# Two transformer layers: forgetting attention, then gated linear and dilated attention, MLPs

A Trainium2 kernel in raw Bass, and a series of changes to it. Each change is traced through the code, then its result is given.

The kernel runs two transformer layers over 256 tokens of width 2048, with the large weight matrices streamed from DRAM in 788 units of eight 128 × 128 blocks. The sync queue loads the units into a ring of four `raw` slots; for each unit the scalar engine writes the high part `whi` and the vector engine the remainder `wlo`, three units ahead of the tensor engine that multiplies them. Projections accumulate in PSUM banks; the vector engine takes them out with the norm scale applied or adds them to the residual, while the scalar engine does squares, exponentials and copies for the heads. Layer 0 has 16 softmax heads with forget gates, and layer 1 has four gated linear heads and eight dilated softmax heads. Every order between queues comes from explicit semaphores such as `raw_landed`, `hi_ready`, `lo_ready`, `unit_used` and `chunk_out`.

## The inputs

The reference program's inputs, by name, type and shape:

~~~text
x: float32 [1, 256, 2048]
positions: int32 [1, 256]
mix_norm: float32 [1, 2048]
ffn_norm: float32 [1, 2048]
fox_w_in: float32 [1, 2048, 6160]
fox_b_f: float32 [1, 16]
fox_q_gain: float32 [1, 128]
fox_k_gain: float32 [1, 128]
fox_w_out: float32 [1, 2048, 2048]
mla_w_in: float32 [0, 2048, 1088]
mla_q_a_gain: float32 [0, 512]
mla_kv_a_gain: float32 [0, 512]
mla_w_q_b: float32 [0, 512, 3072]
mla_w_kv_b: float32 [0, 512, 4096]
mla_q_gain: float32 [0, 192]
mla_k_gain: float32 [0, 192]
mla_w_out: float32 [0, 2048, 2048]
sb_w_in: float32 [0, 2048, 6144]
sb_q_gain: float32 [0, 128]
sb_k_gain: float32 [0, 128]
sb_w_out: float32 [0, 2048, 2048]
sgu_w_in: float32 [0, 2048, 4096]
sgu_v_gain: float32 [0, 2048]
sgu_w_s: float32 [0, 16, 128, 128]
sgu_b_s: float32 [0, 16, 128]
sgu_w_out: float32 [0, 2048, 2048]
ffn_w_up: float32 [1, 2048, 11264]
ffn_conv_w: float32 [1, 3, 11264]
ffn_conv_b: float32 [1, 11264]
ffn_w_down: float32 [1, 5632, 2048]
norm1_g_2: float32 [1, 2048]
w_in_2: float32 [1, 2048, 6160]
gla_gate_w2_2: float32 [1, 16, 512]
gla_gate_b_2: float32 [1, 512]
gla_onorm_g_2: float32 [1, 256]
q_norm_g_2: float32 [1, 128]
k_norm_g_2: float32 [1, 128]
rel_bias_2: float32 [32, 8]
w_out_2: float32 [1, 2048, 2048]
norm2_g_2: float32 [1, 2048]
w_gate_2: float32 [1, 2048, 5632]
w_up_2: float32 [1, 2048, 5632]
w_down_2: float32 [1, 5632, 2048]
~~~

## The kernel

This version passes the check below. Parts that the changes do not touch are left out, as marked.

~~~python
from contextlib import ExitStack
import numpy as np
import concourse.bass as bass
from concourse import mybir
F32 = mybir.dt.float32
F32R = mybir.dt.float32r
BF16 = mybir.dt.bfloat16
I32 = mybir.dt.int32
ALU = mybir.AluOpType
ACT = mybir.ActivationFunctionType
AX_X = mybir.AxisListType.X
P = 128
S = 256
D = 2048
KC = D // P
FF = 5632
FC = FF // P
EPS = 1e-6
BLOCKS = 8
UW = BLOCKS * P
RING = 4
AHEAD = 3
FOX_HEADS = 16
GLA_HEADS = 4
DIL_HEADS = 8
GLA_DV = 256
GLA_CHUNK = 64
GLA_TAU = 16.0
HEAD_UNITS = 6
GLA_UNITS = 12
REL_BUCKETS = 32
REL_MAX_DIST = 2048
DIL_PATTERNS = ((128, 1), (512, 4), (2048, 16))
NEG_INF = -1e30
TOEPLITZ = 384
IN_CHUNKS = 49
U_IN = 2 * IN_CHUNKS
U_OUT = 2 * KC
U_UP = 4 * FC
U_DOWN = KC * FC // BLOCKS
U_LAYER = U_IN + U_OUT + U_UP + U_DOWN
UNITS = 2 * U_LAYER
C_LAYER = IN_CHUNKS + KC + 2 * FC + KC
COL = {}
# ... lines 45 to 48 left out
VECTORS = sum(n for _, n in COL.values())
class Pos:
    def __init__(self, base, per=0, i=0):
        self.base, self.per, self.i = base, per, i
    def unit(self, k):
        return self.base + k + self.per * self.i
    def slot(self, k):
        return (self.base + k) % RING
    def lap(self, k):
        return (self.base + k) // RING + self.per // RING * self.i
def build(nc, wstream, xt, vectors, identity, dist_onehot, rel_bias, gate_w2, scan_keep, gla_mask, fox_mask, out):
    with ExitStack() as ctx:
        def sb(name, shape, dt=F32):
            return ctx.enter_context(nc.sbuf_tensor(name, shape, dt))
        def sem(name):
            return ctx.enter_context(nc.semaphore(name))
# ... lines 65 to 89 left out
        def place(start):
            at = [start]
            def put(name, shape, dt=F32):
                t = nc.alloc_sbuf_tensor_at(name, shape, dt, offset=at[0])
                at[0] += int(np.prod(shape[1:])) * 4
                assert at[0] <= nc.sbuf_usable_end, (name, at[0])
                return t
            return put, at
# ... lines 98 to 108 left out
        ln_qk = put("ln_qk", [P, 2, S])
        rstd_qk = put("rstd_qk", [P, 2, S])
        v_t = put("v_t", [P, S])
        v_tok = put("v_tok", [P, 2, P])
        biased = put("biased", [P, 3 * P])
        probs = put("probs", [P, 3 * P])
        probs_t = put("probs_t", [P, 3 * P])
        head_o = put("head_o", [P, S])
        stat = put("stat", [P, 2, 4])
        at_gla = at_att[0]
        put, _ = place(at_gla)
        f_z, f_negabs, f_exp, f_ln, f_neg, f_cum, f_one = (put(f"f_{i}", [P, S]) for i in range(7))
        mask_sb = put("mask_sb", [P, P])
        dist_sb = put("dist_sb", [REL_BUCKETS + 1, TOEPLITZ])
        rel_sb = put("rel_sb", [REL_BUCKETS + 1, DIL_HEADS])
        dist_bias = put("dist_bias", [DIL_HEADS, TOEPLITZ])
        put, at_tab = place(at_tables)
        toeplitz = put("toeplitz", [P, DIL_HEADS, S])
        eb = put("eb", [P, GLA_HEADS, S])
        enb = put("enb", [P, GLA_HEADS, S])
        assert at_tab[0] <= at_tables + FOX_HEADS * S * 4
        put, _ = place(at_gla)
        g_q, g_k = put("g_q", [P, S]), put("g_k", [P, S])
        g_qt, g_kt, g_kd = put("g_qt", [P, S]), put("g_kt", [P, S]), put("g_kd", [P, S])
        g_v = put("g_v", [P, 2, S])
# ... lines 134 to 143 left out
        g_mask = put("g_mask", [P, GLA_CHUNK], I32)
        w2_sb = put("w2_sb", [16, GLA_HEADS * P])
        put, at_z = place(at_tables + FOX_HEADS * S * 4)
        ga = put("ga", [16, S])
# ... lines 148 to 152 left out
        dist_dram = nc.dram_tensor("dist_scratch", [DIL_HEADS, P, TOEPLITZ], F32)
        decay_dram = nc.dram_tensor("decay_scratch", [FOX_HEADS, S], F32)
        def bank(name):
            return ctx.enter_context(nc.psum_tensor(name, [P, 512], F32))
# ... lines 157 to 183 left out
        def column(name, c=0):
            return vec[:, bass.ds(COL[name][0] + c, 1)]
# ... lines 186 to 199 left out
        UNIT_DIL = L1.unit_heads + GLA_HEADS * GLA_UNITS
        CHUNK_DIL = L1.chunk_heads + GLA_HEADS * 6
        class Heads:
            def __init__(self, kind, n, unit0, chunk0, count0, mix0):
                self.kind, self.n, self.unit0, self.chunk0, self.count0, self.mix0 = kind, n, unit0, chunk0, count0, mix0
            def pos(self, i):
                return Pos(self.unit0, 2 * HEAD_UNITS, i)
        FOX = Heads("fox", FOX_HEADS, L0.unit_heads, L0.chunk_heads, 0, 0)
        DIL = Heads("dil", DIL_HEADS, UNIT_DIL, CHUNK_DIL, FOX_HEADS, 2 * GLA_HEADS)
# ... lines 209 to 211 left out
            def load(u, slot):
                sp.dma_start(raw[slot][:, :], wstream[u, :, :]).then_inc(raw_landed[slot], 16)
            sp.dma_start(xres[:, :, :], xt).then_inc(x_landed, 16)
            for u in range(RING):
                load(u, u)
            with sp.Fori(1, UNITS // RING) as lap:
                for slot in range(RING):
                    sp.wait_ge(lo_ready, RING * lap + slot - RING + 1)
                    load(RING * lap + slot, slot)
            sp.wait_ge(out_stored, 16 * KC)
        @block.gpsimd
        def _(pool):
            def bring(dst, src, done):
                pool.dma_start(dst, src).then_inc(done, 16)
            bring(vec[:, :], vectors, consts_landed)
            bring(ident[:, :], identity, consts_landed)
            bring(mask_sb[:, :], fox_mask, consts_landed)
            bring(dist_sb[:, :], dist_onehot, consts_landed)
            bring(rel_sb[0:REL_BUCKETS, :], rel_bias, consts_landed)
            pool.wait_ge(bias_out, 1)
            bring(dist_dram[:, :, :], dist_bias[:, :].rearrange("h (a w) -> h a w", a=1).to_broadcast([DIL_HEADS, P, TOEPLITZ]),
                  bias_stored)
            pool.wait_ge(decay_out, 1)
            bring(decay_dram[:, :], f_cum[0:FOX_HEADS, :], decay_stored)
            pool.wait_ge(decay_stored, 16)
            bring(decay_row[:, :, :], bass.AP(decay_dram, 0, [[0, P], [S, FOX_HEADS], [1, S]]), decay_landed)
            pool.wait_ge(bias_stored, 16)
            pool.wait_ge(unit_used, L1.unit_in)
            bring(w2_sb[:, :], gate_w2, tables_landed)
            bring(g_mask[:, :], gla_mask, tables_landed)
            bring(g_keep[:, :], scan_keep, tables_landed)
            for h in range(DIL_HEADS):
                bring(toeplitz[:, h, :], bass.AP(dist_dram, (h * P * TOEPLITZ) + P - 1, [[TOEPLITZ - 1, P], [1, S]]), tables_landed)
        @block.tensor
        def _(pe):
            def unit(pos, k, blocks, x_hi, x_lo):
# ... lines 248 to 258 left out
                mm.then_inc(unit_used, 1)
            def half(pos, k, bank_no, part, x_hi, x_lo, late=None):
                late = late or {}
                unit(pos, k, [(bank_no, 8 * part + j, part == 0 and j == 0, part == 1 and j == 7, late.get(8 * part + j))
                              for j in range(BLOCKS)], x_hi, x_lo)
            def whole(pos, k, bank_no, chunk):
                pe.wait_ge(chunk_out, chunk - 2)
                half(pos, k, bank_no, 0, xs_hi, xs_lo)
                half(pos, k + 1, bank_no, 1, xs_hi, xs_lo)
            def norm_mean(n):
# ... lines 269 to 271 left out
                elif n:
                    pe.wait_ge(rstd_ready, n)
                pe.matmul(b_mean[:, 0:S], mean_d[:, :], sq_sum[:, :], start=True, stop=True).then_inc(mean_ready, 1)
            def head_mean(h):
                pe.wait_ge(qk_sq, 2 * h + 2)
                pe.matmul(b_mean[:, :], mean_h[:, :], sq_qk[:, :, :].rearrange("p a s -> p (a s)"),
                          start=True, stop=True).then_inc(qk_mean, 1)
            def head_scores(h, kind):
                pe.wait_ge(qk_ready, 2 * h + 2)
# ... lines 281 to 290 left out
            def head_turn(h):
                pe.wait_ge(probs_ready, 2 * h + 2)
                for part, col in ((0, 0), (1, P), (2, 2 * P)):
                    mm = pe.transpose(b_turn[:, col:col + P], probs[:, part * P:(part + 1) * P], ident[:, :])
                mm.then_inc(probs_turned, 1)
            def head_values(h, means):
# ... lines 297 to 299 left out
                pe.matmul(b_mean[:, P:S], v_tok[:, 0, :], probs_t[:, P:S], start=True, stop=False)
                pe.matmul(b_mean[:, P:S], v_tok[:, 1, :], probs_t[:, S:3 * P], start=False, stop=True).then_inc(head_ready, 1)
            def head(run, pos, h, k0, lag):
                n = run.count0 + h
                chunk = run.chunk0 + 3 * h
# ... lines 305 to 321 left out
            def gla_intra(g):
                pe.wait_ge(g_qk_ready, g + 1)
                for n in range(4):
                    r = GLA_CHUNK * (n % 2)
                    c = slice(GLA_CHUNK * n, GLA_CHUNK * (n + 1))
                    mm = pe.matmul(b_score[r:r + GLA_CHUNK, GLA_CHUNK * (n // 2):GLA_CHUNK * (n // 2 + 1)],
                                   g_kt[:, c], g_qt[:, c], start=True, stop=True)
                for t in range(2):
                    mm = pe.transpose(b_turn[:, t * P:(t + 1) * P], g_kd[:, t * P:(t + 1) * P], ident[:, :])
                mm.then_inc(g_intra, 1)
            def gla_turn_v(g, lag):
                pe.wait_ge(chunk_out, L1.chunk_heads + 6 * g + 4)
                if lag:
                    pe.wait_ge(g_gated, g)
                for t in range(2):
                    for c in range(2):
                        mm = pe.transpose(b_val[:, t * GLA_DV + c * P:t * GLA_DV + (c + 1) * P],
                                          g_v[:, c, t * P:(t + 1) * P], ident[:, :])
                mm.then_inc(g_vturned, 1)
            def gla_chunk_states(g):
                pe.wait_ge(g_v_ready, g + 1)
                pe.wait_ge(g_kd_ready, g + 1)
                pe.wait_ge(g_intra_ready, g + 1)
                for n in range(3):
                    r = GLA_CHUNK * (n % 2)
                    o = b_turn[:, 0:GLA_DV] if n == 1 else b_score[:, GLA_DV * (n // 2):GLA_DV * (n // 2 + 1)]
                    mm = pe.matmul(o, g_kdtok[r:r + GLA_CHUNK, n // 2, :], g_vtok[r:r + GLA_CHUNK, n // 2, :],
                                   start=True, stop=True)
                mm.then_inc(g_cs, 1)
            def gla_outputs(g):
                pe.wait_ge(g_states, 3 * g + 3)
                for n in (1, 2, 3, 0):
                    r = GLA_CHUNK * (n % 2)
                    rows = slice(r, r + GLA_CHUNK)
                    o = b_mean[rows, GLA_DV * (n // 2):GLA_DV * (n // 2 + 1)]
                    if n:
                        pe.matmul(o, g_qt[:, GLA_CHUNK * n:GLA_CHUNK * (n + 1)], g_state[:, n - 1, :], start=True, stop=False)
                    mm = pe.matmul(o, g_attn[rows, n // 2, :], g_vtok[rows, n // 2, :], start=n == 0, stop=True)
                mm.then_inc(g_out, 1)
            def gla_turn_out(g):
                pe.wait_ge(g_on_ready, 2 * g + 2)
                for c in range(2):
                    for t in range(2):
                        mm = pe.transpose(b_val[:, c * S + t * P:c * S + (t + 1) * P], g_on[:, t, c * P:(c + 1) * P], ident[:, :])
                mm.then_inc(g_turned, 1)
            def gla_head(g, pos):
                chunk = L1.chunk_heads + 6 * g
                after = {0: lambda: gla_outputs(g - 1), 2: lambda: gla_turn_out(g - 1),
                         7: lambda: gla_intra(g), 9: lambda: gla_turn_v(g, True), 10: lambda: gla_chunk_states(g)}
                for c in range(6):
                    pe.wait_ge(chunk_out, chunk + c - 2)
                    for part in range(2):
                        half(pos, 2 * c + part, 1 + c % 3, part, xs_hi, xs_lo)
                        after.get(2 * c + part, lambda: None)()
            def project(layer, run):
                last = run.count0 + run.n - 1
                between = {0: (lambda: head_values(last - 1, last + 1), lambda: head_scores(last, run.kind)),
                           2: (lambda: head_turn(last),), 3: (lambda: pe.wait_ge(head_copied, last), lambda: head_values(last, last + 1))}
                def group(pos, i, tail):
                    for part in range(2):
                        for c in range(4):
# ... lines 383 to 385 left out
                            if tail and part == 0 and c == 0:
                                late = {0: (mix_ready, run.count0 + run.n - 2)}
                                if layer.n:
                                    pe.wait_ge(g_mixed, GLA_HEADS)
                            if tail and part == 1 and c == 0:
                                late = {KC - 2: (mix_ready, run.count0 + run.n - 1), KC - 1: (mix_ready, run.count0 + run.n)}
# ... lines 392 to 398 left out
            def up(layer):
                norm = 2 * layer.n + 1
                def pairs(pos, i, first):
                    for j in range(2):
                        for part in range(2):
                            for c in range(2):
                                if part == 0:
                                    pe.wait_ge(chunk_out, layer.chunk_up + 4 * i + 2 * j + c - 3)
                                late = {}
                                if first and j == 0 and c == 0:
                                    late = {8 * part + m: (xs_ready, KC * norm + 8 * part + m + 1) for m in (0, 7)}
                                    if part == 0:
                                        late = {0: (xs_ready, KC * norm + 8)}
                                half(pos, 4 * j + 2 * part + c, 2 * j + c, part, xs_hi, xs_lo, late)
                                if first and j == 0 and part == 0 and c == 1:
                                    norm_mean(norm)
                pairs(Pos(layer.unit_up), 0, True)
                with pe.Fori(1, FC // 2) as i:
                    pairs(Pos(layer.unit_up, 8, i), i, False)
            def down(layer):
                with pe.Fori(0, 2) as i:
                    pos = Pos(layer.unit_down, U_DOWN // 2, i)
                    pe.wait_ge(hid_split, FC * (layer.n + 1))
                    for k in range(U_DOWN // 2):
                        blocks = []
                        for b in range(BLOCKS * k, BLOCKS * (k + 1)):
                            c, kc = divmod(b, FC)
                            if kc == 0:
                                pe.wait_ge(chunk_out, layer.chunk_down + 8 * i + c - 3)
                            blocks.append((c % 4, kc, kc == 0, kc == FC - 1, None))
                        unit(pos, k, blocks, hid_hi, hid_lo)
            pe.wait_ge(consts_landed, 16 * 5)
            pe.wait_ge(setup_done, 1)
            pe.matmul(b_score[0:DIL_HEADS, 0:TOEPLITZ], rel_sb[:, :], dist_sb[:, :], start=True, stop=True).then_inc(bias_made, 1)
            for part in range(2):
                half(Pos(0), part, 0, part, xs_hi, xs_lo, {8 * part + j: (xs_ready, 8 * part + j + 1) for j in range(BLOCKS)})
            norm_mean(0)
            for j in range(2):
                chunk = FOX.chunk0 + 3 * j
                for c, (k, bank_no) in enumerate(((0, 1), (2, 2), (4, 3))):
# ... lines 439 to 444 left out
                    if c == 0 and j:
                        head_scores(j - 1, "fox")
                pe.wait_ge(qk_rstd, j) if j else pe.wait_ge(rstd_ready, 1)
                head_mean(j)
            with pe.Fori(1, FOX_HEADS // 2) as i:
# ... lines 450 to 459 left out
            def gates():
                pe.wait_ge(tables_landed, 16 * (3 + DIL_HEADS))
                pe.wait_ge(chunk_out, L1.chunk_in + 1)
                for g in range(GLA_HEADS):
                    o = (b_score, b_turn)[g // 2][:, (g % 2) * S:(g % 2 + 1) * S]
                    mm = pe.matmul(o, w2_sb[:, g * P:(g + 1) * P], ga[:, :], start=True, stop=True)
                mm.then_inc(gate_pre, 1)
            for c in range(6):
                pe.wait_ge(chunk_out, L1.chunk_heads + c - 2)
                for part in range(2):
# ... lines 470 to 477 left out
                    if k == 10:
                        gla_chunk_states(0)
            with pe.Fori(1, GLA_HEADS) as g:
                gla_head(g, Pos(L1.unit_heads, GLA_UNITS, g))
            for j in range(2):
                chunk = DIL.chunk0 + 3 * j
                n = DIL.count0 + j
                for c in range(3):
                    pe.wait_ge(chunk_out, chunk + c - 2)
                    for part in range(2):
                        k = 2 * c + part
                        half(Pos(DIL.unit0), HEAD_UNITS * j + k, 1 + c, part, xs_hi, xs_lo)
                        if not j and k == 0:
                            gla_outputs(GLA_HEADS - 1)
                        if not j and k == 2:
                            gla_turn_out(GLA_HEADS - 1)
                        if j and k == 1:
                            head_scores(n - 1, "dil")
                        if j and k == 4:
                            head_turn(n - 1)
                pe.wait_ge(qk_rstd, n) if j else pe.wait_ge(g_on_ready, 2 * GLA_HEADS)
                head_mean(n)
            with pe.Fori(1, DIL_HEADS // 2) as i:
                for j in range(2):
                    head(DIL, DIL.pos(i), 2 * i + j, HEAD_UNITS * j, 2)
            project(L1, DIL)
# ... lines 504 to 506 left out
        def _(act):
            def split_hi(pos, k):
                k += AHEAD
                slot = pos.slot(k)
                act.wait_ge(raw_landed[slot], 16 * pos.lap(k) + 16)
                if pos.per or pos.base + k >= RING:
                    act.wait_ge(unit_used, pos.unit(k) - RING + 1)
                act.activation(whi[slot][:, :], raw[slot][:, :], ACT.Copy).then_inc(hi_ready, 1)
            def residual(n, c, chunk):
                act.wait_ge(chunk_out, chunk + 1)
                act.activation(xs_hi[:, c, :], xres[:, c, :], ACT.Copy, scale=column(f"norm{n}", c)).then_inc(xs_hi_ready, 1)
                act.activation(sq_x[:, slot2(c), :], xres[:, c, :], ACT.Square).then_inc(sq_ready, 1)
            def slot2(c):
                return c % 2 if isinstance(c, int) else c.static % 2
# ... lines 521 to 525 left out
            def square(n, which, chunk):
                act.wait_ge(chunk_out, chunk + 1)
                act.activation(sq_qk[:, which, :], qk[:, which, :], ACT.Square).then_inc(qk_sq, 1)
# ... lines 529 to 533 left out
            def copy_v(n):
                act.wait_ge(v_turned, n + 1)
                act.activation(v_tok[:, :, :].rearrange("p a s -> p (a s)"), b_val[:, 0:S], ACT.Copy).then_inc(v_ready, 1)
# ... lines 537 to 541 left out
            def copy_probs_t(n):
                act.wait_ge(probs_turned, n + 1)
                act.activation(probs_t[:, :], b_turn[:, 0:3 * P], ACT.Copy).then_inc(probs_t_ready, 1)
            def head_hi(n, at):
                act.wait_ge(head_copied, n + 1)
                act.activation(mix_hi[:, at, :], head_o[:, :], ACT.Copy).then_inc(mix_hi_ready, 1)
            def head_step(run, n, at, s, chunk, lag, own=True):
                if s == 0 and lag >= 1:
                    head_rstd(n - 1)
# ... lines 551 to 561 left out
            def tail_step(run, s):
                n = run.count0 + run.n
                at = run.mix0 + run.n
                if s == 0:
                    head_rstd(n - 1)
                if s == 1:
                    head_hi(n - 2, at - 2)
                    copy_v(n - 1)
                    exps(n - 1)
                if s == 3:
                    copy_probs_t(n - 1)
                if s == 4:
                    head_hi(n - 1, at - 1)
            def gla_step(g, s, chunk, lag, own=True):
                if s == 1 and lag:
                    act.wait_ge(g_out, g)
# ... lines 578 to 614 left out
            act.wait_ge(x_landed, 16)
            act.wait_ge(consts_landed, 16 * 5)
            for c in range(KC):
                act.activation(xs_hi[:, c, :], xres[:, c, :], ACT.Copy, scale=column("norm0", c)).then_inc(xs_hi_ready, 1)
# ... lines 619 to 623 left out
            def in_head_chunk(layer):
                for s in range(2):
                    if layer.n and s == 0:
                        residual(2, KC - 1, L1.chunk_in - 1)
                    split_hi(Pos(layer.unit_in), s)
            in_head_chunk(L0)
            norm_rstd(0)
            def forget_gates():
                act.wait_ge(f_step, 3)
                act.activation(f_exp[0:FOX_HEADS, :], f_negabs[0:FOX_HEADS, :], ACT.Exp).then_inc(f_act, 1)
                act.wait_ge(f_act, 1)
                act.activation(f_ln[0:FOX_HEADS, :], f_exp[0:FOX_HEADS, :], ACT.Ln, bias=1.0).then_inc(f_act, 1)
            def softmax_heads(run, extra=None):
                for i in range(1):
                    for j in range(2):
                        for s in range(HEAD_UNITS):
                            if extra:
                                extra(j, s)
                            head_step(run, run.count0 + j, run.mix0 + j, s, run.chunk0 + 3 * j, j)
                            split_hi(run.pos(0), HEAD_UNITS * j + s)
                with act.Fori(1, run.n // 2) as i:
                    for j in range(2):
                        h = 2 * i + j
                        for s in range(HEAD_UNITS):
                            head_step(run, run.count0 + h, run.mix0 + h, s, run.chunk0 + 3 * h, 2)
                            split_hi(run.pos(i), HEAD_UNITS * j + s)
            def project(layer, run):
                n = 2 * layer.n + 1
                for s in range(8):
                    tail_step(run, s)
                    if s >= 5:
                        residual(n, s - 5, layer.chunk_out + s - 5)
                    split_hi(Pos(layer.unit_out), s)
                with act.Fori(1, KC // 4) as i:
                    pos = Pos(layer.unit_out, 8, i)
                    for s in range(8):
                        if s == 0:
                            act.wait_ge(chunk_out, layer.chunk_out + 4 * i)
                            act.activation(xs_hi[:, 4 * i - 1, :], xres[:, 4 * i - 1, :], ACT.Copy,
                                           scale=column(f"norm{n}", 4 * i - 1)).then_inc(xs_hi_ready, 1)
                            act.activation(sq_x[:, 1, :], xres[:, 4 * i - 1, :], ACT.Square).then_inc(sq_ready, 1)
                        if s >= 5:
                            c = s - 5
                            act.wait_ge(chunk_out, layer.chunk_out + 4 * i + c + 1)
                            act.activation(xs_hi[:, 4 * i + c, :], xres[:, 4 * i + c, :], ACT.Copy,
                                           scale=column(f"norm{n}", 4 * i + c)).then_inc(xs_hi_ready, 1)
                            act.activation(sq_x[:, c % 2, :], xres[:, 4 * i + c, :], ACT.Square).then_inc(sq_ready, 1)
                        split_hi(pos, s)
            def up(layer):
                def turn(pos, i, first):
                    for j in range(2):
                        for s in range(4):
                            if first and j == 0 and s == 0:
                                residual(2 * layer.n + 1, KC - 1, layer.chunk_up - 1)
                            if first and j == 0 and s == 2:
                                norm_rstd(2 * layer.n + 1)
                            if s == 0 and not (first and j == 0):
                                up_val(layer, 2 * i + j - 1, layer.chunk_up + 4 * i + 2 * j - 2)
                            up_step(layer, 2 * i + j, s, layer.chunk_up + 4 * i + 2 * j)
                            split_hi(pos, 4 * j + s)
                turn(Pos(layer.unit_up), 0, True)
                with act.Fori(1, FC // 2) as i:
                    turn(Pos(layer.unit_up, 8, i), i, False)
            def down_turn(layer, pos, i, first):
                done = {(FC * (c + 1) - 1) // BLOCKS + 1: c for c in range(8)}
                for k in range(U_DOWN // 2):
# ... lines 690 to 695 left out
                    if layer.n == 0 or not isinstance(i, int) or i * (U_DOWN // 2) + k + AHEAD < U_DOWN:
                        split_hi(pos, k)
            def down_chunk(layer, i, c):
                if layer.n == 0:
# ... lines 700 to 707 left out
            def down(layer):
                down_turn(layer, Pos(layer.unit_down), 0, True)
                down_turn(layer, Pos(layer.unit_down + U_DOWN // 2), 1, False)
# ... lines 711 to 739 left out
        def _(dve):
            def split_lo(pos, k):
                k += AHEAD
                slot = pos.slot(k)
                dve.wait_ge(hi_ready, pos.unit(k) + 1)
                dve.tensor_tensor(wlo[slot][:, :], raw[slot][:, :], whi[slot][:, :], ALU.subtract).then_inc(lo_ready, 1)
            def add_residual(pos, k, c, chunk, bank_no):
                dve.wait_ge(unit_used, pos.unit(k))
                dve.tensor_tensor(xres[:, c, :], acc[bank_no][:, 0:S], xres[:, c, :], ALU.add).then_inc(chunk_out, 1)
            def norm_chunk(n, c, par, chunk_no):
                dve.wait_ge(xs_hi_ready, chunk_no + 1)
                dve.scalar_tensor_tensor(out=xs_lo[:, c, :], in0=xres[:, c, :], scalar=column(f"norm{n}", c),
                                         in1=xs_hi[:, c, :], op0=ALU.mult, op1=ALU.subtract).then_inc(xs_ready, 1)
                dve.wait_ge(sq_ready, chunk_no + 1)
                if isinstance(c, int) and c == 0:
                    dve.tensor_copy(sq_sum[:, :], sq_x[:, par, :]).then_inc(sumsq, 1)
                else:
                    dve.wait_ge(sumsq, chunk_no)
                    dve.tensor_tensor(sq_sum[:, :], sq_sum[:, :], sq_x[:, par, :], ALU.add).then_inc(sumsq, 1)
            def take(dst, bank_no, last_unit):
                dve.wait_ge(unit_used, last_unit + 1)
                rows = dst.shape[0]
                dve.tensor_tensor(dst, acc[bank_no][0:rows, 0:S], rstd[0:rows, :], ALU.mult).then_inc(chunk_out, 1)
# ... lines 763 to 768 left out
            def softmax_max(run, n, h):
# ... lines 770 to 779 left out
                for t in range(2):
                    dve.wait_ge(row_max, 2 * n + t + 1)
                    dve.tensor_scalar(stat[:, t, 1:2], stat[:, t, 0:1], -1.0, None, ALU.mult).then_inc(neg_max, 1)
            def softmax_norm(n):
                dve.wait_ge(exp_ready, 2 * n + 2)
                dve.reciprocal(stat[:, :, 3], stat[:, :, 2]).then_inc(row_inv, 1)
                dve.wait_ge(row_inv, n + 1)
                for t, (a, b) in enumerate(((0, P), (P, 3 * P))):
                    dve.tensor_scalar(probs[:, a:b], probs[:, a:b], stat[:, t, 3:4], None, ALU.mult).then_inc(probs_ready, 1)
            def copy_head(n):
                dve.wait_ge(head_ready, n + 1)
                dve.tensor_copy(head_o[:, :], b_mean[:, 0:S]).then_inc(head_copied, 1)
            def head_lo(n, at):
                dve.wait_ge(mix_hi_ready, n + 1)
                dve.tensor_tensor(mix_lo[:, at, :], head_o[:, :], mix_hi[:, at, :], ALU.subtract).then_inc(mix_ready, 1)
            def head_step(run, n, h, s, pos, k0, lag):
                at = run.mix0 + h
                if s == 0 and lag >= 1:
# ... lines 798 to 813 left out
            def tail_step(run, s, unit0):
                n, h = run.count0 + run.n, run.n
                at = run.mix0 + run.n
                if s == 0:
                    take(v_t[:, :], 3, unit0 - 1)
                    norm_qk(run, n - 1)
                if s == 1:
                    copy_head(n - 2)
                    softmax_max(run, n - 1, h - 1)
                if s == 2:
                    head_lo(n - 2, at - 2)
                    softmax_norm(n - 1)
                if s == 4:
                    copy_head(n - 1)
                    head_lo(n - 1, at - 1)
            def gla_step(g, s, pos, lag, own=True):
                chunk = lambda c: pos.unit(2 * c + 1)
                if s == 0 and lag:
                    take(g_r[:, 1, :], 3, pos.unit(-1))
                if s == 1 and lag:
                    dve.wait_ge(g_rstd, g)
                    for t in range(2):
                        dve.tensor_scalar(g_on[:, t, :], b_mean[:, t * GLA_DV:(t + 1) * GLA_DV], g_stat[:, t, 2:3], None,
                                          ALU.mult).then_inc(g_on_ready, 1)
                    dve.wait_ge(g_exp, g)
                    dve.tensor_scalar(g_e[:, :, :], g_e[:, :, :], 1.0, None, ALU.add).then_inc(g_sig, 1)
                    dve.wait_ge(g_sig, 2 * g - 1)
                    dve.reciprocal(g_silu[:, :, :], g_e[:, :, :]).then_inc(g_sig, 1)
# ... lines 842 to 899 left out
            def up_gate(layer, j, last_unit, bank_no):
                if layer.n == 0:
                    take(up_g[:, 2:S + 2], bank_no, last_unit)
                    conv_taps(up_g, tap_g, j, 2 * j)
                else:
                    take(up_g[:, 2:S + 2], bank_no, last_unit)
            def up_val(layer, j, last_unit, bank_no):
                take(up_v[:, 2:S + 2], bank_no, last_unit)
                if layer.n == 0:
                    conv_taps(up_v, tap_v, FC + j, 2 * j + 1)
                    dve.wait_ge(taps, 4 * j + 4)
                else:
                    dve.wait_ge(chunk_out, layer.chunk_up + 2 * j + 2)
                src = tap_v[:, :] if layer.n == 0 else up_v[:, 2:S + 2]
                dve.wait_ge(silu_ready, FC * layer.n + j + 1)
                dve.tensor_tensor(hid[:, :], silu_g[:, :], src, ALU.mult).then_inc(hid_ready, 1)
            def hid_low(layer, j):
                dve.wait_ge(hid_hi_ready, FC * layer.n + j + 1)
                dve.tensor_tensor(hid_lo[:, j, :], hid[:, :], hid_hi[:, j, :], ALU.subtract).then_inc(hid_split, 1)
            dve.memset(mean_d[:, :], 1.0 / D)
            dve.memset(mean_h[:, :], 1.0 / P)
            dve.memset(eps[:, :], EPS)
            dve.memset(up_g[:, :], 0.0)
            dve.memset(up_v[:, :], 0.0)
            dve.memset(f_one[:, :], 1.0)
            dve.memset(rel_sb[REL_BUCKETS:REL_BUCKETS + 1, :], 1.0)
            dve.wait_ge(consts_landed, 16 * 5)
            dve.tensor_copy(ident_bf[:, :], ident[:, :])
            dve.tensor_copy(maskneg_bf[:, :], mask_sb[:, :])
            scale = float(P) ** -0.5
            for a, (name, by) in enumerate((("fox_q", scale), ("fox_k", 1.0), ("dil_q", scale), ("dil_k", 1.0))):
                last = dve.tensor_scalar(qk_gain[:, a:a + 1], column(name), by, None, ALU.mult)
            last.then_inc(setup_done, 1)
            dve.wait_ge(x_landed, 16)
            for c in range(KC):
                norm_chunk(0, c, c % 2, c)
                if c % 4 == 1 and c < 4 * AHEAD:
                    split_lo(Pos(0), c // 4 - AHEAD)
            dve.wait_ge(bias_made, 1)
            dve.tensor_copy(dist_bias[:, :], b_score[0:DIL_HEADS, 0:TOEPLITZ]).then_inc(bias_out, 1)
            for s in range(2):
                split_lo(Pos(0), s)
            def forget_gates():
                r = slice(0, FOX_HEADS)
                dve.wait_ge(rstd_ready, 1)
                take(f_z[r, :], 0, 1)
                dve.wait_ge(chunk_out, 1)
                dve.tensor_scalar(f_z[r, :], f_z[r, :], column("fox_b")[r, :], None, ALU.add).then_inc(f_step, 1)
                dve.wait_ge(f_step, 1)
                dve.scalar_tensor_tensor(out=f_negabs[r, :], in0=f_z[r, :], scalar=-1.0, in1=f_z[r, :], op0=ALU.mult, op1=ALU.min).then_inc(f_step, 1)
                dve.tensor_scalar(f_neg[r, :], f_z[r, :], -1.0, 0.0, ALU.mult, ALU.max).then_inc(f_step, 1)
            def forget_sum():
                r = slice(0, FOX_HEADS)
                dve.wait_ge(f_act, 2)
# ... lines 954 to 989 left out
            def up(layer):
                n = 2 * layer.n + 1
                def turn(pos, i, first):
                    for j in range(2):
                        pair = 2 * i + j
                        for s in range(4):
                            k = 4 * j + s
                            start = first and j == 0
                            if start and s == 0:
                                add_residual(pos, 0, KC - 1, 0, 3)
                                norm_chunk(n, KC - 1, 1, KC * n + KC - 1)
                            if start and s == 3:
                                dve.wait_ge(rstd_ready, n + 1)
                            if s == 0 and not start:
                                up_val(layer, pair - 1, pos.unit(k - 1), (2 * j - 1) % 4)
                            if s == 1 and not start:
                                hid_low(layer, pair - 1)
                            if s == 3:
                                up_gate(layer, pair, pos.unit(k - 1), 2 * j)
                            split_lo(pos, k)
                turn(Pos(layer.unit_up), 0, True)
                with dve.Fori(1, FC // 2) as i:
                    turn(Pos(layer.unit_up, 8, i), i, False)
            def down(layer):
                done = {(FC * (c + 1) - 1) // BLOCKS + 1: c for c in range(8)}
                for i in range(2):
                    pos = Pos(layer.unit_down + i * U_DOWN // 2)
                    for k in range(U_DOWN // 2):
                        if i == 0 and k == 0:
                            up_val(layer, FC - 1, pos.unit(-1), 3)
                            hid_low(layer, FC - 1)
                        c = done.get(k, -1 if k == 0 and i else None)
                        if c is not None:
                            add_residual(pos, k, 8 * i + c, 0, c % 4)
                        if pos.unit(k) + AHEAD < UNITS:
                            split_lo(pos, k)
                        if c is not None and layer.n == 0:
                            norm_chunk(2, 8 * i + c, c % 2, 2 * KC + 8 * i + c)
            def fox_extra(j, s):
                if (j, s) == (0, 0):
                    forget_gates()
                if (j, s) == (0, 2):
                    forget_sum()
                if (j, s) == (1, 0):
                    dve.wait_ge(decay_landed, 16)
            softmax_heads(FOX, fox_extra)
            project(L0, FOX)
            up(L0)
            down(L0)
            for s in range(2):
                if s == 0:
# ... lines 1041 to 1043 left out
            def gate_ranks():
                dve.wait_ge(rstd_ready, 3)
                take(ga[:, :], 0, L1.unit_in + 1)
                dve.memset(g_attn[:, :, :], 0.0)
            def gate_decays():
                dve.wait_ge(gate_pre, 1)
                for g in range(GLA_HEADS):
                    z = dve.tensor_scalar(g_z[:, g, :], (b_score, b_turn)[g // 2][:, (g % 2) * S:(g % 2 + 1) * S],
                                          column("gate_b", g), None, ALU.add)
                z.then_inc(gate_step, 1)
                dve.wait_ge(gate_step, 1)
# ... lines 1055 to 1059 left out
                dve.wait_ge(gate_step, 4)
                for g in range(GLA_HEADS):
                    scan = dve.tensor_tensor_scan(g_l[:, g, :], g_keep[:, :], g_z[:, g, :], 0.0, ALU.mult, ALU.add)
                scan.then_inc(gate_step, 1)
            for s in range(GLA_UNITS):
# ... lines 1065 to 1068 left out
                gla_step(0, s, Pos(L1.unit_heads), False)
                split_lo(Pos(L1.unit_heads), s)
            with dve.Fori(1, GLA_HEADS) as g:
                for s in range(GLA_UNITS):
                    gla_step(g, s, Pos(L1.unit_heads, GLA_UNITS, g), True)
                    split_lo(Pos(L1.unit_heads, GLA_UNITS, g), s)
            softmax_heads(DIL, lambda j, s: gla_step(GLA_HEADS, s, Pos(DIL.unit0), True, False) if j == 0 else None)
            project(L1, DIL)
            up(L1)
            down(L1)
            add_residual(Pos(UNITS), 0, KC - 1, 0, 3)
def shape_constants():
    span = 127 + P - np.arange(TOEPLITZ)
    pos = np.maximum(span, 0)
    exact = REL_BUCKETS // 2
    large = exact + (np.log(np.maximum(pos, 1) / exact) / np.log(REL_MAX_DIST / exact) * (REL_BUCKETS - exact)).astype(np.int64)
    bucket = np.where(pos < exact, pos, np.minimum(large, REL_BUCKETS - 1))
    times = sum(((span >= 0) & (span % d == 0) & (span <= w)).astype(int) for w, d in DIL_PATTERNS)
    onehot = np.zeros((REL_BUCKETS + 1, TOEPLITZ), np.float32)
    onehot[bucket, np.arange(TOEPLITZ)] = 1.0
    onehot[REL_BUCKETS] = np.where(times > 0, np.log(np.maximum(times, 1)), NEG_INF)
    scan_keep = np.ones((P, S), np.float32)
    scan_keep[:, ::GLA_CHUNK] = 0.0
    key, query = np.arange(P)[:, None] % GLA_CHUNK, np.arange(GLA_CHUNK)[None, :]
    above = np.arange(P)[None, :] > np.arange(P)[:, None]
    return {
        "identity": np.eye(P, dtype=np.float32),
        "dist_onehot": onehot,
        "scan_keep": scan_keep,
        "gla_mask": (key <= query).astype(np.int32),
        "fox_mask": np.where(above, NEG_INF, 0.0).astype(np.float32),
    }
def units_in(w, order):
    a = w.reshape(2, BLOCKS, P, -1, P).transpose(3, 0, 2, 1, 4)[order]
    return a.reshape(-1, P, BLOCKS, P)
def units_out(w):
    return w.reshape(2, BLOCKS, P, KC // 4, 4, P).transpose(3, 0, 4, 2, 1, 5).reshape(-1, P, BLOCKS, P)
def units_up(gate, val):
    a = np.stack([gate, val]).reshape(2, 2, BLOCKS, P, FC, P)
    return a.transpose(4, 1, 0, 3, 2, 5).reshape(-1, P, BLOCKS, P)
def units_down(w):
    a = w.reshape(FC, P, KC, P).transpose(2, 0, 1, 3).reshape(-1, BLOCKS, P, P)
    return a.transpose(0, 2, 1, 3)
def with_narrow(wide, narrow):
    fill = np.zeros((D, P - narrow.shape[1]), np.float32)
    return np.concatenate([wide, narrow, fill], axis=1)
def kernel(**inputs):
    import concourse.bacc as bacc
    from concourse.bass_utils import run_bass_kernel_spmd
    a = {k: np.asarray(v) for k, v in inputs.items()}
    hd = FOX_HEADS * P
    fox_order = [3 * FOX_HEADS] + [FOX_HEADS * part + h for h in range(FOX_HEADS) for part in range(3)]
    w1 = with_narrow(a["fox_w_in"][0][:, :3 * hd], a["fox_w_in"][0][:, 3 * hd:])
    w2 = a["w_in_2"][0]
    cut = 2 * GLA_HEADS * P + 2 * GLA_HEADS * GLA_DV
    w2 = with_narrow(np.concatenate([w2[:, :cut], w2[:, cut + 16:]], axis=1), w2[:, cut:cut + 16])
    second = [IN_CHUNKS - 1]
    for g in range(GLA_HEADS):
# ... lines 1127 to 1133 left out
    def cols(v):
        return v.reshape(-1, P).T
# ... lines 1136 to 1152 left out
    for name, v in arrays.items():
        aps[name] = nc.dram_tensor(name, v.shape, mybir.dt.from_np(v.dtype), kind="ExternalInput").ap()
    aps["out"] = nc.dram_tensor("out", (P, KC, S), F32, kind="ExternalOutput").ap()
# ... lines 1156 to 1159 left out
~~~

## The check

Each version is built for the chip and then run in the instruction-level simulator with its race detector on. The run must end, and the outputs must be finite and agree with the reference within bounds. A version can fail by a data race (a PSUM bank conflict among them), a semaphore race, a deadlock, NaN or inf, wrong values, a read of memory that it has not written, or a refusal by the build. The simulator fills memory that was never written with NaN and refuses most reads of bytes that still belong to an earlier tile.

## Change 1, to the kernel above

~~~diff
--- before.py
+++ after.py
@@ -118,7 +118,6 @@
         at_gla = at_att[0]
         put, _ = place(at_gla)
         f_z, f_negabs, f_exp, f_ln, f_neg, f_cum, f_one = (put(f"f_{i}", [P, S]) for i in range(7))
-        mask_sb = put("mask_sb", [P, P])
         dist_sb = put("dist_sb", [REL_BUCKETS + 1, TOEPLITZ])
         rel_sb = put("rel_sb", [REL_BUCKETS + 1, DIL_HEADS])
         dist_bias = put("dist_bias", [DIL_HEADS, TOEPLITZ])
@@ -225,7 +224,7 @@
                 pool.dma_start(dst, src).then_inc(done, 16)
             bring(vec[:, :], vectors, consts_landed)
             bring(ident[:, :], identity, consts_landed)
-            bring(mask_sb[:, :], fox_mask, consts_landed)
+            bring(maskneg_bf[:, :], fox_mask, consts_landed)
             bring(dist_sb[:, :], dist_onehot, consts_landed)
             bring(rel_sb[0:REL_BUCKETS, :], rel_bias, consts_landed)
             pool.wait_ge(bias_out, 1)
@@ -348,8 +347,10 @@
                     mm = pe.matmul(o, g_kdtok[r:r + GLA_CHUNK, n // 2, :], g_vtok[r:r + GLA_CHUNK, n // 2, :],
                                    start=True, stop=True)
                 mm.then_inc(g_cs, 1)
-            def gla_outputs(g):
+            def gla_outputs(g, lag):
                 pe.wait_ge(g_states, 3 * g + 3)
+                if lag:
+                    pe.wait_ge(g_on_ready, 2 * g)
                 for n in (1, 2, 3, 0):
                     r = GLA_CHUNK * (n % 2)
                     rows = slice(r, r + GLA_CHUNK)
@@ -366,7 +367,7 @@
                 mm.then_inc(g_turned, 1)
             def gla_head(g, pos):
                 chunk = L1.chunk_heads + 6 * g
-                after = {0: lambda: gla_outputs(g - 1), 2: lambda: gla_turn_out(g - 1),
+                after = {0: lambda: gla_outputs(g - 1, True), 2: lambda: gla_turn_out(g - 1),
                          7: lambda: gla_intra(g), 9: lambda: gla_turn_v(g, True), 10: lambda: gla_chunk_states(g)}
                 for c in range(6):
                     pe.wait_ge(chunk_out, chunk + c - 2)
@@ -488,7 +489,7 @@
                         k = 2 * c + part
                         half(Pos(DIL.unit0), HEAD_UNITS * j + k, 1 + c, part, xs_hi, xs_lo)
                         if not j and k == 0:
-                            gla_outputs(GLA_HEADS - 1)
+                            gla_outputs(GLA_HEADS - 1, True)
                         if not j and k == 2:
                             gla_turn_out(GLA_HEADS - 1)
                         if j and k == 1:
@@ -925,7 +926,6 @@
             dve.memset(rel_sb[REL_BUCKETS:REL_BUCKETS + 1, :], 1.0)
             dve.wait_ge(consts_landed, 16 * 5)
             dve.tensor_copy(ident_bf[:, :], ident[:, :])
-            dve.tensor_copy(maskneg_bf[:, :], mask_sb[:, :])
             scale = float(P) ** -0.5
             for a, (name, by) in enumerate((("fox_q", scale), ("fox_k", 1.0), ("dil_q", scale), ("dil_k", 1.0))):
                 last = dve.tensor_scalar(qk_gain[:, a:a + 1], column(name), by, None, ALU.mult)
@@ -1078,6 +1078,7 @@
             down(L1)
             add_residual(Pos(UNITS), 0, KC - 1, 0, 3)
 def shape_constants():
+    import ml_dtypes
     span = 127 + P - np.arange(TOEPLITZ)
     pos = np.maximum(span, 0)
     exact = REL_BUCKETS // 2
@@ -1096,7 +1097,7 @@
         "dist_onehot": onehot,
         "scan_keep": scan_keep,
         "gla_mask": (key <= query).astype(np.int32),
-        "fox_mask": np.where(above, NEG_INF, 0.0).astype(np.float32),
+        "fox_mask": np.where(above, NEG_INF, 0.0).astype(ml_dtypes.bfloat16),
     }
 def units_in(w, order):
     a = w.reshape(2, BLOCKS, P, -1, P).transpose(3, 0, 2, 1, 4)[order]
~~~

The change drops `mask_sb`, loads a bfloat16 `fox_mask` by DMA directly into `maskneg_bf`, and adds a `g_on_ready` wait to `gla_outputs`. Two things are to be checked: whether every reader of `maskneg_bf` is ordered after the DMA counted in `consts_landed`, and whether the count `2 * g` that `gla_outputs` awaits is reached without depending on work queued behind that wait.

Five `bring` calls count into `consts_landed`: `vec`, `ident`, `maskneg_bf`, `dist_sb` and `rel_sb`. At 16 each, 80 means that all five have landed; the Trainium skill's DMA page says that only the full count shows this. The tensor engine opens with `pe.wait_ge(consts_landed, 16 * 5)`, the scalar engine passes the same wait before its first `xs_hi` activation, and the vector engine passes it right after its opening memsets. A reader of `maskneg_bf` on any of these queues comes after the DMA, and -1e30 is finite in bfloat16.

With `lag` set, step 1 of `gla_step(g, ...)` raises `g_on_ready` twice, to 2g in total. `gla_head(g)` calls `gla_outputs(g - 1, True)`, which waits for 0, 2 and 4 at g = 1, 2 and 3; the call among the dilated heads waits for 6. On the same tensor queue `gla_turn_out(0)`, `(1)` and `(2)`, in the preceding heads, have already waited for `2 * g + 2`, which is 2, 4 and 6. Each new wait is met when it is reached and needs nothing queued behind it.

Verdict: it passes the check.

Result: the version passed the check.

## Change 2, on top of change 1

This one passes the check and is taken as given; a later change starts from it.

~~~diff
--- before.py
+++ after.py
@@ -1025,6 +1025,8 @@
                             split_lo(pos, k)
                         if c is not None and layer.n == 0:
                             norm_chunk(2, 8 * i + c, c % 2, 2 * KC + 8 * i + c)
+            for_gates = {(0, 1): forget_gates, (0, 2): forget_sum}
+            softmax_heads_extra = lambda j, s: for_gates[(j, s)]() if (j, s) in for_gates else None
             def fox_extra(j, s):
                 if (j, s) == (0, 0):
                     forget_gates()
~~~

## Change 3, on top of change 2

~~~diff
--- before.py
+++ after.py
@@ -1099,7 +1099,7 @@
         "dist_onehot": onehot,
         "scan_keep": scan_keep,
         "gla_mask": (key <= query).astype(np.int32),
-        "fox_mask": np.where(above, NEG_INF, 0.0).astype(ml_dtypes.bfloat16),
+        "fox_mask": np.where(above, NEG_INF, 0.0).astype(np.float32),
     }
 def units_in(w, order):
     a = w.reshape(2, BLOCKS, P, -1, P).transpose(3, 0, 2, 1, 4)[order]
~~~

The change makes `shape_constants` return `fox_mask` as float32 instead of bfloat16, while the DMA into `maskneg_bf` stays as written. Two things are to be checked: whether the queue that issues `bring(maskneg_bf[:, :], fox_mask, consts_landed)` may convert between the two element types, and whether the values that land in `maskneg_bf` are the finite mask values its readers expect.

The DRAM inputs are created with `mybir.dt.from_np(v.dtype)`, so `fox_mask` becomes a float32 tensor, while `maskneg_bf` took a bfloat16 source in the version it starts from. `bring` stands under `@block.gpsimd` and calls `pool.dma_start(dst, src)`. The Trainium skill's page on DMA ties a cast during DMA, where source and destination types differ, to software-generated descriptors, which are the ones that GpSimd issues. The queue in use is the one that may convert. The transfer still adds 16 to `consts_landed`, so the waits for `16 * 5` still cover it.

`np.where(above, NEG_INF, 0.0)` holds two values. Zero converts exactly. Bfloat16 has the exponent range of float32, up to about 3.4e38, and eight significant bits, so -1e30 converts to a finite value within one percent of itself. `above` is a strict comparison of column with row, so the diagonal stays zero and every row keeps an unmasked entry. The readers find the finite mask that they need.

Verdict: it passes the check.

Result: the version passed the check.

## Change 4, to the kernel above

~~~diff
--- before.py
+++ after.py
@@ -653,10 +653,10 @@
                     tail_step(run, s)
                     if s >= 5:
                         residual(n, s - 5, layer.chunk_out + s - 5)
-                    split_hi(Pos(layer.unit_out), s)
                 with act.Fori(1, KC // 4) as i:
                     pos = Pos(layer.unit_out, 8, i)
                     for s in range(8):
+                        split_hi(pos, s)
                         if s == 0:
                             act.wait_ge(chunk_out, layer.chunk_out + 4 * i)
                             act.activation(xs_hi[:, 4 * i - 1, :], xres[:, 4 * i - 1, :], ACT.Copy,
@@ -668,7 +668,6 @@
                             act.activation(xs_hi[:, 4 * i + c, :], xres[:, 4 * i + c, :], ACT.Copy,
                                            scale=column(f"norm{n}", 4 * i + c)).then_inc(xs_hi_ready, 1)
                             act.activation(sq_x[:, c % 2, :], xres[:, 4 * i + c, :], ACT.Square).then_inc(sq_ready, 1)
-                        split_hi(pos, s)
             def up(layer):
                 def turn(pos, i, first):
                     for j in range(2):
~~~

The change removes the `split_hi` call from the first eight steps of the scalar engine's `project` and moves the loop's call to the top of each step. Two things are to be checked: whether `hi_ready` reaches every count that `split_lo` waits for, and whether the waits in the moved `split_hi` can be met before the `xs_hi` and `sq_x` writes that now follow it.

Each `split_hi` raises `hi_ready` by one, and `split_lo` for unit u waits for u + 1. The output units start at 98, which is `2 * IN_CHUNKS`. With `AHEAD = 3`, units 0 to 100 have been split on entry to `project`, so `hi_ready` stands at 101. The removed call covered units 101 to 108. `split_lo` for unit 101 or any later unit needs at least 102, so `lo_ready` cannot pass 101 until `hi_ready` does.

The next `split_hi` on the scalar queue is the loop's first, with i = 1 and s = 0: slot 1, lap 25 + 2 = 27. It would wait for `raw_landed[1]` at 448, the load of unit 109. The sync queue stops before that, at unit 105, whose load waits for `lo_ready` at 102. That needs `hi_ready` at 102, an increment that lies behind the scalar engine's own wait.

The stalled vector queue also owes `copy_head(14)` and `softmax_norm(15)`: the scalar queue already stops in `tail_step`, before that `split_hi`, where `head_hi` waits for `head_copied` at 15, and the tensor queue stops where `head_turn` waits for `probs_ready` at 32. The loop's `xs_hi` and `sq_x` writes are never reached, and the kernel deadlocks.

Verdict: it deadlocks.

Result: the version deadlocked.

~~~text
DeadlockException: Deadlock detected!
simulate(): machine quiescent with 35 timeline(s) still parked — deadlock:
  core 0 I-1076: parked on DeviceAcquire { device: Engine { engine: PE, component: WAIT_STAGE }, role: OTHER, parts: DeviceParts { mask: 65535, mode: 0 } }
  core 0 I-1076: parked on SemWait { wait: SyncWait { sync_type: semaphore, id: 141, ant_name: Some("probs_ready"), wait_mode: sem_ge_imm, wait_value: Some(32), wait_reg: None }, receive_overhead_ns: 29 }
  core 0 I-1077: parked on DeviceAcquire { device: Engine { engine: PE, component: WAIT_STAGE }, role: OTHER, parts: DeviceParts { mask: 65535, mode: 0 } }
  core 0 I-1078: parked on DeviceAcquire { device: Engine { engine: PE, component: WAIT_STAGE }, role: OTHER, parts: DeviceParts { mask: 65535, mode: 0 } }
[cut]
~~~
